# A change to a kernel

A Trainium2 kernel in raw Bass. Each change is traced through the code before it is run; then its result is given, and at the end why.

## The inputs

From the reference program:

~~~python
D_MODEL = 1024
BATCH = 1
SEQ = 512
DEPTH = 2
N_EVEN = (DEPTH + 1) // 2
N_ODD = DEPTH // 2
D_FF = 256 * ((8 * D_MODEL // 3 + 255) // 256)
NORM_EPS = 1e-6
SC_WIDTH = D_MODEL // 2
SC_KERNEL = 3
ATT_HEAD_DIM = 64
ATT_HEADS = D_MODEL // 128
ATT_WIDTH = ATT_HEADS * ATT_HEAD_DIM
IDX_HEADS = D_MODEL // 128
IDX_DIM = ATT_HEAD_DIM
TOPK_MAX = 256
Q_BLOCK = 128
EV_MIX_WIDTH = SC_WIDTH + ATT_WIDTH
EV_PROJ = 3 * SC_WIDTH + 3 * ATT_WIDTH + IDX_HEADS * IDX_DIM + IDX_DIM + IDX_HEADS
DN_HEAD_DIM = 128
DN_HEADS = D_MODEL // 128
DN_WIDTH = DN_HEADS * DN_HEAD_DIM
DN_KERNEL = 4
CHUNK = 64
OD_PROJ = 4 * DN_WIDTH + 2 * DN_HEADS
ROPE_THETA = 500000.0
ROPE_DIM = ATT_HEAD_DIM // 4
kernel_name = "hybrid_conv_dsa_gdn_macaron"
_drawn_inputs = setup_inputs
def setup_inputs(seed: int = 0) -> dict:
    key = jax.random.key(seed)
    ks = jax.random.split(key, 16)
    f32 = jnp.float32
    def nrm(k, shape, fan_in):
        return jax.random.normal(k, shape, f32) * fan_in ** -0.5
    x = jax.random.normal(ks[0], (BATCH, SEQ, D_MODEL), f32)
    positions = jnp.broadcast_to(jnp.arange(SEQ, dtype=jnp.int32), (BATCH, SEQ))
    norm_gain = 1.0 + 0.02 * jax.random.normal(ks[1], (DEPTH, 3, D_MODEL), f32)
    ffn_w_gate = nrm(ks[2], (DEPTH, 2, D_MODEL, D_FF), D_MODEL)
    ffn_w_up = nrm(ks[3], (DEPTH, 2, D_MODEL, D_FF), D_MODEL)
    ffn_w_down = nrm(ks[4], (DEPTH, 2, D_FF, D_MODEL), D_FF)
    ev_w_in = nrm(ks[5], (N_EVEN, D_MODEL, EV_PROJ), D_MODEL)
    ev_conv_w = nrm(ks[6], (N_EVEN, SC_KERNEL, SC_WIDTH), SC_KERNEL)
    ev_w_out = nrm(ks[7], (N_EVEN, EV_MIX_WIDTH, D_MODEL), EV_MIX_WIDTH)
    od_w_in = nrm(ks[8], (N_ODD, D_MODEL, OD_PROJ), D_MODEL)
    od_conv_w = nrm(ks[9], (N_ODD, DN_KERNEL, 3 * DN_WIDTH), DN_KERNEL)
    od_a_log = jnp.log(jax.random.uniform(ks[10], (N_ODD, DN_HEADS), f32, 1.0, 16.0))
    dt = jnp.exp(jax.random.uniform(ks[11], (N_ODD, DN_HEADS), f32, math.log(1e-3), math.log(1e-1)))
    od_dt_bias = dt + jnp.log(-jnp.expm1(-dt))
    od_o_gain = 1.0 + 0.02 * jax.random.normal(ks[12], (N_ODD, DN_HEAD_DIM), f32)
    od_w_out = nrm(ks[13], (N_ODD, DN_WIDTH, D_MODEL), DN_WIDTH)
    final_gain = 1.0 + 0.02 * jax.random.normal(ks[14], (D_MODEL,), f32)
    return {"x": x, "positions": positions, "norm_gain": norm_gain,
            "ffn_w_gate": ffn_w_gate, "ffn_w_up": ffn_w_up, "ffn_w_down": ffn_w_down,
            "ev_w_in": ev_w_in, "ev_conv_w": ev_conv_w, "ev_w_out": ev_w_out,
            "od_w_in": od_w_in, "od_conv_w": od_conv_w, "od_a_log": od_a_log,
            "od_dt_bias": od_dt_bias, "od_o_gain": od_o_gain, "od_w_out": od_w_out,
            "final_gain": final_gain}
def setup_inputs(seed=0):
    import zlib
    import numpy as np
    out = dict(_drawn_inputs(seed))
    spreads = {}
    factors = {}
    for name, (base, spread) in spreads.items():
        noise = np.random.default_rng([zlib.crc32(name.encode()), seed]).standard_normal(out[name].shape)
        drawn = base * np.exp(spread * noise) if base else spread * noise
        out[name] = __import__('jax').numpy.asarray(drawn.astype(out[name].dtype))
    for name, factor in factors.items():
        out[name] = (out[name] * factor).astype(out[name].dtype)
    return out
~~~

## The kernel

This version passes the check below. Parts that the changes do not touch are left out, as marked.

~~~python
from contextlib import ExitStack
import numpy as np
import concourse.bass as bass
from concourse import mybir
F32 = mybir.dt.float32
F32R = mybir.dt.float32r
I32 = mybir.dt.int32
ALU = mybir.AluOpType
ACT = mybir.ActivationFunctionType
P = 128
D = 1024
T = 512
KT = D // P
TT = T // P
DFF = 2816
FT = DFF // P
HALF = FT // 2
NFFN = 4
EPS = 1e-6
HEADS = 8
HD = 64
TOPK = T // 4
ROUNDS = TOPK // 8
LEVELS = 7
NEG = -3.0e38
MARK = -3.3e38
SPLIT = -3.15e38
EV_UNITS = [("ik", 0)] + [("iq", m) for m in range(4)] + [("k", m) for m in range(4)] + [("q", m) for m in range(4)] \
# ... lines 29 to 34 stand in the diff
F1_N, F1_S = EVO_N + KT, EVO_S + KT
F2_N, F2_S = F1_N + FFN_UNITS, F1_S + FFN_STEPS
OD_N, OD_S = F2_N + FFN_UNITS, F2_S + FFN_STEPS
# ... lines 38 to 41 left out
GU0, EV0 = 0, 2 * FT
# ... lines 43 to 50 left out
ALIGN = 256
BLK = 16
# ... lines 53 to 78 stand in the diff
def attention_slots():
    slots = len(EV_UNITS) * KT - ATT_SLOT - max(ATT_STEPS.values())
    out = {}
    for p in range(ATT_PAIRS):
        for step, at in ATT_STEPS.items():
            out.setdefault(ATT_SLOT + p * slots // ATT_PAIRS + at, []).append((step, p))
    for steps in out.values():
# ... lines 86 to 92 stand in the diff
CHAIN2 = {"new0": 2, "st0": 4, "ks1": 6, "new1": 8, "st1": 10, "ks2": 12, "new2": 14, "st2": 16, "ks3": 18, "new3": 20,
          "out": 22, "osquare": 23, "osum": 26, "orstd": 28, "fin": 31}
SLOT_0 = {"spread": 10, "decay": 14, "mask": 15, "tri": 16, "kk": 14, "amat": 17, "blocks": 18, "lvl5": 19, "qdec": 22, "lvl6": 23,
# ... lines 96 to 98 left out
FIRST = 12
BLK_TILE = 3
SP_BLOCKS, ACT_BLOCKS = range(5), range(5, BLOCKS)
def delta_slots():
    per = 3 * KT
    out = {}
    for g in range(HEADS):
        for behind, chain in ((2, CHAIN2), (1, CHAIN1)):
            for name, at in chain.items():
                slot = SLOT_0[name] if g == 0 and name in SLOT_0 else per * (g + behind) + FIRST + at
# ... lines 109 to 116 left out
TOKENS = T // 2
# ... lines 118 to 123 left out
STACKED = 16 * 4
# ... lines 125 to 131 left out
def pi_parts(value, count, bits=7):
    parts = []
    for _ in range(count):
        scale = 2.0 ** (np.floor(np.log2(value)) - bits + 1)
# ... lines 136 to 138 left out
def program(nc, A, out):
    with ExitStack() as ctx:
        def sem(name):
            return ctx.enter_context(nc.semaphore(name))
# ... lines 143 to 149 left out
        raw = sb("raw", [4, HALF * P])
# ... lines 151 to 157 left out
        rstd = sb("rstd", [T])
        hf = sb("hf", [2, T])
        const = {name: consts[:, i, :] for i, name in enumerate(CONSTS)}
# ... lines 161 to 180 left out
        ev = Plan()
        emix_hi, emix_lo = ev("emix_hi", [KT, T], F32R), ev("emix_lo", [KT, T], F32R)
        k_dup = ev("k_dup", [HEADS, 2, T], F32R)
        y_f = nc.alloc_sbuf_tensor_at("y_f", [P, 4, T], F32, offset=ev.at)
# ... lines 185 to 191 stand in the diff
        relu_s = sq
        probs = (silu_g, hf)
# ... lines 194 to 200 stand in the diff
        ev_conv = ev("ev_conv", [4, 3])
        def stack(kind, h):
            return (emix_hi, emix_lo)[h % 2][:, (0 if kind == "iq" else 4) + h // 2, :]
        od = Plan()
        omix_hi, omix_lo = od("omix_hi", [KT, T], F32R), od("omix_lo", [KT, T], F32R)
        o_n = nc.alloc_sbuf_tensor_at("o_n", [P, KT, T], F32, offset=region0 + KT * T * 4)
# ... lines 207 to 235 left out
        prod = nc.alloc_psum_tensor("prod", [P, 4, T], F32)
        misc = nc.alloc_psum_tensor("misc", [P, 4, T], F32)
# ... lines 238 to 241 left out
        def tiles(ap):
            return ap.rearrange("p (t c) -> p t c", t=TT)
# ... lines 244 to 250 left out
        hi_ready, lo_ready, unit_done, evac = sem("hi_ready"), sem("lo_ready"), sem("unit_done"), sem("evac")
# ... lines 252 to 254 left out
        ahi_ready, a_ready = sem("ahi_ready"), sem("a_ready")
        act_seq, dve_seq = sem("act_seq"), sem("dve_seq")
# ... lines 257 to 262 stand in the diff
        arcp_ready, probs_ready = sem("arcp_ready"), sem("probs_ready")
        rhi_ready, rlo_ready, stacked = sem("rhi_ready"), sem("rlo_ready"), [sem(f"stacked{i}") for i in range(2)]
# ... lines 265 to 288 left out
        def conv_dst(kind, h):
            return {"q": qc[:, h % 3, :], "k": kc[:, h % 3, :], "v": vc[:, h % 2, :]}.get(kind)
# ... lines 291 to 297 stand in the diff
        def _(sp):
            def load(n, src, i=0):
                if n >= 4:
                    sp.wait_ge(lo_ready, n - 3 + 4 * i)
                sp.dma_start(raw[:, n % 4, 0:unit_width(n)], src).then_inc(raw_in[n % 4], 16)
            def ffn_loads(f, first=0):
# ... lines 304 to 306 left out
                with sp.Fori(1, 2 * FT // 4) as i:
                    for u in range(4):
                        row = i * 4 + (row0 + u)
# ... lines 310 to 312 left out
                with sp.Fori(0, 2 * KT // 4) as i:
                    for u in range(4):
                        n = n0 + 2 * FT + u
                        row = i * 4 + (f * 2 * KT + u)
                        sp.wait_ge(lo_ready, i * 4 + (n - 3))
                        sp.dma_start(raw[:, n % 4, :],
                                     A["wd"][bass.ds(row, 1)].rearrange("a p c -> (a p) c")).then_inc(raw_in[n % 4], 16)
            sp.dma_start(x[:, 0, :], A["x"][:, 0, :]).then_inc(x_in[0], 16)
            sp.dma_start(raw[:, 0, 0:HALF0], A["w8"][GU_ROW[0]][:, 0:HALF0]).then_inc(half_in[0], 16)
            sp.dma_start(x[:, 1, :], A["x"][:, 1, :]).then_inc(x_in[1], 16)
            sp.dma_start(raw[:, 0, HALF0:KT * P], A["w8"][GU_ROW[0]][:, HALF0:KT * P]).then_inc(raw_in[0], 16)
            for k in range(2, KT):
                sp.dma_start(x[:, k, :], A["x"][:, k, :]).then_inc(x_in[k], 16)
            sp.dma_start(raw[:, 1, 0:HALF0], A["w8"][GU_ROW[0] + 1][:, 0:HALF0]).then_inc(half_in[1], 16)
            sp.dma_start(raw[:, 1, HALF0:KT * P], A["w8"][GU_ROW[0] + 1][:, HALF0:KT * P]).then_inc(raw_in[1], 16)
            load(2, A["w8"][GU_ROW[0] + 2])
            load(3, A["w8"][GU_ROW[0] + 3])
            sp.dma_start(consts[:], A["consts"]).then_inc(consts_in, 16)
            sp.dma_start(hf[:, 1, :].bitcast(I32), A["pos"].broadcast_to([P, T])).then_inc(ev_in, 16)
            ffn_loads(0, 4)
            for u in range(4):
                load(EV_N + u, A["w8"][EV0 + u])
            sp.wait_ge(evac, FFN_STEPS)
            sp.dma_start(ev_conv[:], A["ev_conv"]).then_inc(conv_in, 16)
            for u in range(4, len(EV_UNITS) + KT):
                load(EV_N + u, A["w8"][EV0 + u])
                v = u - STACK_LAG
                if 1 <= v < len(EV_UNITS) and EV_UNITS[v][0] in ROPED:
                    kind, m = EV_UNITS[v]
                    pair = split_hl[v % 2]
                    sp.wait_ge(rlo_ready, v + 1)
                    for e in range(2):
                        rows_e = slice(HD * e, HD * e + HD)
                        for half in range(2):
                            rows_h = slice(HD * half, HD * half + HD)
                            if kind == "k":
                                sp.dma_start(k_dup[rows_h, 2 * m + e].bitcast(F32), pair[rows_e, :, :])\
                                    .then_inc(stacked[v % 2], 16)
                            else:
                                sp.dma_start(stack(kind, 2 * m + e)[rows_h].bitcast(F32), pair[rows_e, half, :])\
                                    .then_inc(stacked[v % 2], 16)
# ... lines 354 to 395 left out
        def _(pe):
            def unit(n, bank, k0, acts, first, last, i=0, between=None, wait_k=None):
                pe.wait_ge(lo_ready, n + 1 + 4 * i)
                tiles_n = unit_width(n) // P
                for k in range(tiles_n):
                    if wait_k is not None:
                        wait_k(k)
                    hi, lo = acts(k0 + k)
                    wh = w_hi[:, n % 2, k * P:(k + 1) * P]
                    wl = w_lo[:, n % 2, k * P:(k + 1) * P]
                    pe.matmul(bank, wh, hi, start=first and k == 0, stop=False)
                    pe.matmul(bank, wh, lo, start=False, stop=False)
                    ins = pe.matmul(bank, wl, hi, start=False, stop=last and k == tiles_n - 1)
                    if k == tiles_n - 1:
                        ins.then_inc(unit_done, 1)
                    if between is not None:
                        between(k)
# ... lines 413 to 465 left out
            def ffn_pe(f):
                n0, s0 = FFN_AT[f]
                def pairs(i, first):
                    for u in range(4):
# ... lines 470 to 472 left out
                        bank = prod[:, 2 * (s % 2) + u % 2, :]
# ... lines 474 to 492 left out
            def out_pe(n0, s0, order, acts, wait_k):
                def part(m, cut):
                    bank = prod[:, 2 * ((s0 + m) % 2), :]
# ... lines 496 to 514 left out
                for m in range(2, KT):
                    bank_free(s0 + m)
                    unit(n0 + m, prod[:, 2 * ((s0 + m) % 2), :], 0, acts, True, True)
            pe.wait_ge(zeroed, 1)
            for _ in range(WARM):
# ... lines 520 to 563 stand in the diff
                b, j = p // PAIRS, p % PAIRS
                if p == 0:
                    pe.wait_ge(roped, N_SIDE)
                    pe.wait_ge(stacked[0], 6 * STACKED)
                    pe.wait_ge(stacked[1], 6 * STACKED)
# ... lines 569 to 604 left out
            for u in range(len(EV_UNITS)):
# ... lines 606 to 610 left out
                def between(k, u=u):
                    if u == 1 and k == 0:
                        square_sum(1)
                    for step, q in att_slots.get(u * KT + k, []):
# ... lines 615 to 621 stand in the diff
            ffn_pe(1)
            ffn_pe(2)
            def prep_pe(j):
                if j == 3:
                    pe.wait_ge(evac, OD_S + 1)
# ... lines 627 to 641 left out
            M = [tiles(misc[:, i, :]) for i in range(4)]
# ... lines 643 to 731 left out
            for u in range(len(OD_UNITS)):
# ... lines 733 to 737 left out
                def between(k, u=u):
                    slot = (u - 1) * KT + k
# ... lines 740 to 756 left out
            for c in range(2):
                bank = prod[:, 2 * (s_last % 2) + c, 0:TOKENS]
# ... lines 759 to 773 left out
        def _(act):
            seq = [0]
            def link(ins):
                seq[0] += 1
                ins.then_inc(act_seq, 1)
                act.wait_ge(act_seq, seq[0])
# ... lines 780 to 805 left out
            def ffn_act(f):
                n0, s0 = FFN_AT[f]
                def pair(i, tail=False, peeled=False):
                    for u in range(4):
# ... lines 810 to 817 left out
                        if u % 2 == 1:
                            act.wait_ge(a_scaled, FT * f + u // 2 + 1 + 2 * sem_i)
                            dst = a_hi[:, jj, :] if jj is not None else \
# ... lines 821 to 859 left out
            split(EV_N + 2)
            norm(1)
# ... lines 862 to 875 stand in the diff
                if step == "logits":
# ... lines 877 to 897 left out
                elif step == "values":
# ... lines 899 to 903 left out
                    if b == TT - 1:
                        act.wait_ge(y_taken, p + 1)
                        act.activation(emix_hi[:, 4 + j, :], y_f[:, j, :], ACT.Copy).then_inc(att_hi, 1)
            for u in range(1, len(EV_UNITS) + 1):
                kind, m = EV_UNITS[u - 1]
# ... lines 909 to 920 stand in the diff
                        hi_of = ik_dup[:, 0, :] if kind == "ik" else pair[:, 0, :].bitcast(F32R)
                        act.activation(hi_of, pair[:, 1, :], ACT.Copy).then_inc(rhi_ready, 1)
# ... lines 923 to 929 left out
            def prep_act(j):
                if j == 4:
                    act.wait_ge(ba_tok_in, 1)
                    act.activation(beta[:], ba_tok[:, :, 0:HEADS], ACT.Exp, scale=-1.0).then_inc(gate_exp, 1)
# ... lines 934 to 940 left out
            M = [tiles(misc[:, i, :]) for i in range(4)]
            X = [tiles(prod[:, i, :]) for i in (1, 3)]
            def stage_act(g, name):
# ... lines 944 to 948 left out
                elif name == "decay":
# ... lines 950 to 958 left out
                    row = g_b if g else M[3]
# ... lines 960 to 1011 left out
            for u in range(1, len(OD_UNITS) + 1):
                kind, h = OD_UNITS[u - 1]
                dst = conv_dst(kind, h)
                for k in range(KT):
                    slot = (u - 1) * KT + k
# ... lines 1017 to 1049 left out
        def _(dve):
            seq = [0]
            def link(ins):
                seq[0] += 1
                ins.then_inc(dve_seq, 1)
                dve.wait_ge(dve_seq, seq[0])
# ... lines 1056 to 1097 left out
            def ffn_dve(f):
                n0, s0 = FFN_AT[f]
                def pair(i, tail=False, head=False):
                    for u in range(4):
# ... lines 1102 to 1118 left out
                        else:
# ... lines 1120 to 1127 left out
                            if tail:
                                hi, dst = a_hi[:, FT - 2 + u // 2, :], a_lo[:, FT - 2 + u // 2, :]
                            else:
                                hi, dst = (t[:, bass.ds(i * 2 + u // 2, 1), :].rearrange("p a c -> p (a c)")
# ... lines 1132 to 1154 left out
            dve.memset(rstd[:], 0.0).then_inc(zeroed, 1)
            for k in range(2):
                a = slice(k * HALF0, (k + 1) * HALF0)
                dve.wait_ge((half_hi, hi_ready)[k], 1)
                ins = dve.tensor_tensor(w_lo[:, 0, a], raw[:, 0, a], w_hi[:, 0, a].bitcast(F32), ALU.subtract)
                ins.then_inc((half_lo, lo_ready)[k], 1)
            for k in range(KT):
# ... lines 1162 to 1191 stand in the diff
                    dve.wait_ge(rot_done, 1)
# ... lines 1193 to 1198 stand in the diff
                    dve.tensor_tensor(ik, ik, ubuf[:], ALU.add).then_inc(roped, 1)
                    link(dve.tensor_tensor(cosT[:], cosT[:], rstd[:], ALU.mult))
# ... lines 1201 to 1212 stand in the diff
                if step == "logits":
# ... lines 1214 to 1221 left out
                    dve.tensor_scalar(amax_n[:], amax[:], -1.0, None, ALU.mult).then_inc(masked, 1)
                elif step == "scale":
                    dve.wait_ge(exp_done, p + 1)
                    dve.reciprocal(arcp[:], asum[:]).then_inc(arcp_ready, 1)
                elif step == "mix" and b == TT - 1:
                    dve.wait_ge(att_hi, j + 1)
                    dve.tensor_tensor(emix_lo[:, 4 + j, :], y_f[:, j, :], emix_hi[:, 4 + j, :].bitcast(F32), ALU.subtract)\
                        .then_inc(att_ready, 1)
# ... lines 1230 to 1256 stand in the diff
                        dve.tensor_tensor(act_f[:, m % 2, :], cbuf[:], bank, ALU.mult).then_inc(evac, 1)
# ... lines 1258 to 1273 stand in the diff
                    dve.wait_ge(evac, EV_S + u + 1)
                    dve.tensor_tensor(act_f[:, m % 2, :], act_f[:, m % 2, :], rstd[:], ALU.mult).then_inc(y_conv, 1)
                elif kind == "b" and k == 5:
                    dve.wait_ge(emhi, m + 1)
# ... lines 1278 to 1292 stand in the diff
                residual(m, EVO_S + m, EVO_N + m + 1, 1.0)
                lo(2, m)
# ... lines 1295 to 1326 left out
            M = [tiles(misc[:, i, :]) for i in range(4)]
# ... lines 1328 to 1339 left out
                        ins = dve.tensor_tensor_reduce(diag[:, t, :], M[0][:, t, :], const["ident"], 1.0, EPS,
                                                       ALU.mult, ALU.add, rk2[:, t:t + 1])
# ... lines 1342 to 1397 left out
            def od_finish(u, k):
                kind, h = OD_UNITS[u]
                bank = prod[:, 2 * ((OD_S + u) % 2), :]
                if k == 0:
# ... lines 1402 to 1405 left out
                    dst = {"ba": hf[:, 0, :], "z": hf[:, h % 2, :]}.get(kind, pre)
# ... lines 1407 to 1418 left out
                elif kind in "qkv" and k in TAP_SLOTS:
                    dst = conv_dst(kind, h)
# ... lines 1421 to 1431 left out
            for u in range(1, len(OD_UNITS) + 1):
                for k in range(KT):
                    slot = (u - 1) * KT + k
# ... lines 1435 to 1443 left out
            bank = 2 * ((F3_S + FT + KT - 1) % 2)
# ... lines 1445 to 1457 left out
        def _(pool):
            def same(m):
                return m.unsqueeze(1).broadcast_to([P, TT, P])
            def mask(l):
                pool.tensor_tensor(b_lvl[l], a_mat[:], same(const[f"level{l}"]), ALU.mult).then_inc(b_made, 1)
            def add_squares(r):
                for m in range(1, KT - (r == 6)):
# ... lines 1465 to 1468 left out
                    pool.tensor_tensor(sq_acc[:], a, sq[:, m % 2, :], ALU.add).then_inc(acc_done, 1)
                    pool.wait_ge(acc_done, ACCS * r + m)
            for m in range(1, KT // 2):
                pool.wait_ge(sq_ready, m + 1)
                a = sq0[:, 0, :] if m == 1 else sq_acc[:]
# ... lines 1474 to 1479 stand in the diff
                    if n == POOL_UNIT:
                        pool.wait_ge(lo_ready, EV_N + n)
                    pool.wait_ge(hi_ready, EV_N + n + 1)
                    w = slice(0, KT * P)
                    pool.tensor_tensor(w_lo[:, (EV_N + n) % 2, w], raw[:, (EV_N + n) % 4, w],
                                       w_hi[:, (EV_N + n) % 2, w].bitcast(F32), ALU.subtract).then_inc(lo_ready, 1)
                if EV_UNITS[v][0] == "ik":
                    pool.wait_ge(rhi_ready, 1)
                    pool.tensor_tensor(ik_dup[:, 1, :], split_hl[0][:, 1, :], ik_dup[:, 0, :].bitcast(F32), ALU.subtract)\
                        .then_inc(rlo_ready, 1)
                elif EV_UNITS[v][0] in ROPED:
                    pool.wait_ge(rhi_ready, v + 1)
# ... lines 1492 to 1497 stand in the diff
                if name == "tri":
                    pool.wait_ge(dec_exp, g + 1)
                    if g >= 2:
                        pool.wait_ge(gram_used, 2 * (g - 1))
                    pool.tensor_tensor(dec_t[:, g % 2], dec[:], same(const["tri"]), ALU.mult).then_inc(dec_ready, 1)
# ... lines 1503 to 1509 left out
                        pool.tensor_copy(rows[:], const["block_eye"][:, 0:BLK].unsqueeze(1).broadcast_to([P, TT, BLK]))\
# ... lines 1511 to 1538 left out
            for slot in sorted(od_slots):
                for g, name in od_slots[slot]:
                    stage_pool(g, name)
            for r in (5, 6):
                add_squares(r)
# ... lines 1544 to 1559 stand in the diff
        s = 2 ** (l - 1)
        c[f"level{l}"] = (i // (2 * s) == j // (2 * s)) & (i // s % 2 == 1) & (j // s % 2 == 0)
    return np.ascontiguousarray(np.stack([np.asarray(c[n], np.float32) for n in CONSTS], axis=1))
# ... lines 1563 to 1569 stand in the diff
    from concourse.bass_utils import run_bass_kernel_spmd
    (x, positions, norm_gain, ffn_w_gate, ffn_w_up, ffn_w_down, ev_w_in, ev_conv_w, ev_w_out, od_w_in, od_conv_w,
     od_a_log, od_dt_bias, od_o_gain, od_w_out, final_gain) = (np.asarray(a) for a in (
         x, positions, norm_gain, ffn_w_gate, ffn_w_up, ffn_w_down, ev_w_in, ev_conv_w, ev_w_out, od_w_in, od_conv_w,
         od_a_log, od_dt_bias, od_o_gain, od_w_out, final_gain))
    def unit(w, cols):
        u = np.zeros((w.shape[0] // P, P, P), w.dtype)
        at = 0
        for lo, n in cols:
            u[:, :, at:at + n] = w[:, lo:lo + n].reshape(-1, P, n)
            at += n
        return u.transpose(1, 0, 2).reshape(P, -1)
    w8 = np.empty((ROWS8, P, KT * P), x.dtype)
    wd = np.empty((NFFN * 2 * KT, P, HALF * P), x.dtype)
    for f in range(NFFN):
        gate, up, down = (w[f // 2, f % 2] for w in (ffn_w_gate, ffn_w_up, ffn_w_down))
        for j in range(FT):
            w8[GU_ROW[f] + 2 * j] = unit(gate, [(j * P, P)])
            w8[GU_ROW[f] + 2 * j + 1] = unit(up, [(j * P, P)])
# ... lines 1589 to 1597 stand in the diff
    for m in range(KT):
        w8[EVO0 + m] = unit(ev_w_out[0], [(m * P, P)])
        w8[ODO0 + m] = unit(od_w_out[0], [(m * P, P)])
# ... lines 1601 to 1619 left out
~~~

## The check

Each version is built for the chip and then run in the instruction-level simulator with its race detector on. The run must end, and the outputs must be finite and agree with the reference within bounds. A version can fail by a data race, a semaphore race, a deadlock, NaN or inf, wrong values, a read of memory that it has not written, or a refusal by the build. The simulator fills memory that was never written with NaN and refuses most reads of bytes that still belong to an earlier tile.

## Change 1, to the kernel above

~~~diff
--- before.py
+++ after.py
@@ -29,6 +29,7 @@
     + [("v", m) for m in range(4)] + [(w, m) for m in range(4) for w in "cxb"]
 OD_UNITS = [("ba", 0)] + [(w, h) for h in range(HEADS) for w in "kqv"] + [("z", h) for h in range(HEADS)]
 ROPED = ("iq", "k", "q")
+V_FIRST = EV_UNITS.index(("v", 0))
 FFN_UNITS, FFN_STEPS = 2 * FT + 2 * KT, FT + KT
 EV_N, EV_S = FFN_UNITS, FFN_STEPS
 EVO_N, EVO_S = EV_N + len(EV_UNITS), EV_S + len(EV_UNITS)
@@ -53,26 +54,30 @@
 BLOCKS = P // BLK
 LOW = 4
 UPPER = range(LOW + 1, LEVELS + 1)
-CONSTS = ["ident", "ones", "tri", "neg_future", "rot", "dup", "dup_rot", "block", "block_eye"] + [f"level{l}" for l in UPPER]
+CONSTS = ["ident", "ones", "tri", "neg_future", "dup", "dup_rot", "block", "block_eye"] + [f"level{l}" for l in UPPER]
 def unit_width(n):
     for n0, _ in FFN_AT:
         if n0 + 2 * FT <= n < n0 + FFN_UNITS:
             return HALF * P
     return KT * P
 PAIRS = HEADS // 2
+IDX_ORDER = [(1, 0), (1, 1), (2, 0), (1, 2), (2, 1), (1, 3), (2, 2), (2, 3), (3, 0), (3, 1), (3, 2), (3, 3)]
+IDX_FROM, IDX_PLACES, ADD_PLACES = 5, (2, 5), (6, 7)
+TOP_PLACES = {8: (2, 4), 9: (2, 4), 10: (2, 4), 11: (1, 2, 4), 12: (1, 2, 4), 13: (2, 4, 7), 14: (1, 2, 4, 5, 7),
+              15: (1, 2, 4, 5, 7), 16: (1, 2, 4, 5, 7), 17: (1, 2, 4, 5, 7), 18: (2, 5, 7), 19: (2, 7), 20: (2, 7),
+              21: (2, 7), 22: (2, 7), 23: (5,), 24: (5,)}
 def ev_extras():
-    idx = [("idx", b, j) for b in range(1, TT) for j in range(PAIRS)]
-    top = [("top", b, r) for b in range(1, TT) for r in range(ROUNDS)]
-    out = {}
-    for u in range(len(EV_UNITS)):
-        for k in (3, 6):
-            if u >= 7 and idx:
-                out[u * KT + k] = [idx.pop(0)]
-        for k in (2, 4, 5, 7) if 14 <= u < 18 else (2, 5, 7):
-            if u >= 9 and top:
-                out[u * KT + k] = [top.pop(0)]
-    assert not idx and not top
-    return out
+    index, add, top = {}, {}, {}
+    for i, pair in enumerate(IDX_ORDER):
+        u = IDX_FROM + i // 2
+        index[u * KT + IDX_PLACES[i % 2]] = pair
+        add[u * KT + ADD_PLACES[i % 2]] = pair
+    rounds = [(b, r) for b in range(1, TT) for r in range(ROUNDS)]
+    for u, places in TOP_PLACES.items():
+        for k in places:
+            top[u * KT + k] = rounds.pop(0)
+    assert not rounds
+    return index, add, top
 POOL_UNIT = 4
 ATT_SLOT = 17 * KT + 7
 ATT_STEPS = {"logits": 0, "scale": 3, "turn": 7, "values": 10, "mix": 12}
@@ -86,7 +91,6 @@
         steps.sort(key=lambda e: e[1])
     return out
 STACK_LAG = 5
-SCORE_LAG = 3
 CHAIN1 = {"spread": -22, "decay": -18, "mask": -17, "tri": -15, "kk": -14, "amat": -13, "blocks": -11, "lvl5": -9,
           "qdec": -6, "lvl6": -5, "rows": -4, "rk": 4, "cv": 5, "gram": 6, "intra": 8, "kdec": 9, "lvl7": 6, "turn": 12, "y5": 14, "t5": 16,
           "y6": 18, "t6": 20, "y7": 22, "t7": 24}
@@ -185,7 +189,7 @@
         cosT, sinT = ev("cosT", [T]), ev("sinT", [T])
         ik_dup = ev("ik_dup", [2, T], F32R)
         vtok = ev("vtok", [TT, 4, P])
-        roped_in = hf
+        turned_in, swapped = hf[:, 0, :], hf[:, 1, :]
         cbuf, ubuf = ev("cbuf", [T]), sq_acc
         score3 = ev("score3", [T])
         score = {1: raw[:, 0, KT * P:KT * P + 2 * P], 2: raw[:, 1, KT * P:KT * P + 3 * P], 3: score3[:]}
@@ -194,7 +198,8 @@
         split_hl = (silu_g, act_f)
         probsT = ev("probsT", [2, TT, P])
         relu_of = (sq[:], probsT[:].rearrange("p e t c -> p e (t c)"))
-        w_idx = ev("w_idx", [TT, HEADS])
+        w_idx, rstd_tok = ev("w_idx", [TT, HEADS]), ev("rstd_tok", [TT])
+        rstd_2 = cosT
         top8 = ev("top8", [8])
         amax, asum = ev("amax", [2]), ev("asum", [2])
         amax_n, arcp = ev("amax_n", [2]), ev("arcp", [2])
@@ -257,6 +262,7 @@
         ev_in, conv_in, od_in = sem("ev_in"), sem("conv_in"), sem("od_in")
         ang_ready, trig_ready = sem("ang_ready"), sem("trig_ready")
         rot_done, roped = sem("rot_done"), sem("roped")
+        sine_ready, swap_in, swap_zero, r2_ready = sem("sine_ready"), sem("swap_in"), sem("swap_zero"), sem("r2_ready")
         idx_mm, relu_done, idx_added = sem("idx_mm"), sem("relu_done"), sem("idx_added")
         y_conv, emhi, emix_ready = sem("y_conv"), sem("emhi"), sem("emix_ready")
         logit_mm, masked, exp_done = sem("logit_mm"), sem("masked"), sem("exp_done")
@@ -291,7 +297,7 @@
         def conv_channel(kind, h):
             return "qkv".index(kind) * HEADS + h
         block = ctx.enter_context(nc.Block())
-        extras = ev_extras()
+        index_at, add_at, top_at = ev_extras()
         att_slots = attention_slots()
         od_slots = delta_slots()
         @block.sync
@@ -520,44 +526,38 @@
                 pe.matmul(misc[:, 3, 0:TOKENS], rstd[:, 0:P], rstd[:, 0:TOKENS], start=True, stop=True)
             ffn_pe(0)
             def idx_pe(b, j):
-                p = (b - 1) * PAIRS + j
+                p = IDX_ORDER.index((b, j))
                 if p == 0:
                     pe.wait_ge(rlo_ready, 1)
-                    pe.wait_ge(stacked[0], 2 * STACKED)
-                    pe.wait_ge(stacked[1], 2 * STACKED)
                 else:
                     pe.wait_ge(relu_done, p)
+                pe.wait_ge(stacked[(j + 1) % 2], STACKED * (j // 2 + 1))
                 w = (b + 1) * P
                 for e in range(2):
                     for part in range(2):
                         ins = pe.matmul(misc[:, 1 + e, 0:w], stack("iq", 2 * j + e)[:, b * P:(b + 1) * P],
                                         ik_dup[:, part, 0:w], start=part == 0, stop=part == 1)
                 ins.then_inc(idx_mm, 1)
-            def ev_extra_pe(slot):
-                for kind, b, j in extras.get(slot, []):
-                    if kind == "idx":
-                        idx_pe(b, j)
             def ev_side_pe(u):
                 kind, m = EV_UNITS[u]
                 if kind == "ik":
                     pe.wait_ge(evac, EV_S + 1)
                     pe.wait_ge(rstd_ready, 2)
-                    pe.matmul(misc[:, 0, :], const["dup"], roped_in[:, 0, :], start=True, stop=True)
-                    pe.matmul(misc[:, 1, :], const["dup_rot"], roped_in[:, 0, :], start=True, stop=True)
+                    pe.matmul(misc[:, 0, :], const["dup"], turned_in, start=True, stop=True)
+                    pe.matmul(misc[:, 1, :], const["dup_rot"], turned_in, start=True, stop=True)
                     for t in range(TT):
-                        ins = pe.matmul(misc[:, 2, t * HEADS:(t + 1) * HEADS], roped_in[:, 0, t * P:(t + 1) * P],
-                                        const["ident"][:, HD:HD + HEADS], start=True, stop=True)
+                        pe.matmul(misc[:, 2, t * HEADS:(t + 1) * HEADS], turned_in[:, t * P:(t + 1) * P],
+                                  const["ident"][:, HD:HD + HEADS], start=True, stop=True)
+                    for t in range(TT):
+                        at = TT * HEADS + t
+                        ins = pe.matmul(misc[:, 2, at:at + 1], rstd[:, t * P:(t + 1) * P], const["ident"][:, 0:1],
+                                        start=True, stop=True)
                     ins.then_inc(rot_done, 1)
-                elif kind in ROPED:
-                    pe.wait_ge(evac, EV_S + u + 1)
-                    pe.wait_ge(roped, u)
-                    pe.matmul(misc[:, 0, :], const["rot"], roped_in[:, u % 2, :], start=True, stop=True)\
-                        .then_inc(rot_done, 1)
                 elif kind == "v":
                     pe.wait_ge(evac, EV_S + u + 1)
                     pe.wait_ge(roped, u)
                     for t in range(TT):
-                        ins = pe.transpose(misc[:, 0, t * P:(t + 1) * P], roped_in[:, u % 2, t * P:(t + 1) * P],
+                        ins = pe.transpose(misc[:, 0, t * P:(t + 1) * P], hf[:, u % 2, t * P:(t + 1) * P],
                                            const["ident"])
                     ins.then_inc(rot_done, 1)
             def att_logits(p):
@@ -615,7 +615,8 @@
                         att_pe(step, q)
                     if k == (7 if u <= 2 else 3):
                         ev_side_pe(u - 1)
-                    ev_extra_pe(u * KT + k)
+                    if u * KT + k in index_at:
+                        idx_pe(*index_at[u * KT + k])
                 unit(EV_N + u, prod[:, 2 * (s % 2), :], 0, h_act, True, True, between=between)
             out_pe(EVO_N, EVO_S, (0, 1, 2, 4, 5, 6, 7, 3), lambda k: (emix_hi[:, k, :], emix_lo[:, k, :]),
                    lambda k: pe.wait_ge(emix_ready, k + 1) if k < 4 else pe.wait_ge(att_ready, k - 3))
@@ -862,14 +863,35 @@
             act.wait_ge(ang_ready, 1)
             for i in range(2):
                 act.activation((sinT, cosT)[i][:], hf[:, i, :], ACT.Sin).then_inc(trig_ready, 1)
-            def ev_extra_act(slot):
-                for kind, b, j in extras.get(slot, []):
-                    if kind == "idx":
-                        p, w = (b - 1) * PAIRS + j, (b + 1) * P
-                        act.wait_ge(idx_mm, p + 1)
-                        if p >= 2:
-                            act.wait_ge(idx_added, 2 * (p - 1))
-                        act.activation(relu_of[p % 2][:, :, 0:w], misc[:, 1:3, 0:w], ACT.Relu).then_inc(relu_done, 1)
+            def idx_act(b, j):
+                p, w = IDX_ORDER.index((b, j)), (b + 1) * P
+                act.wait_ge(idx_mm, p + 1)
+                if p >= 2:
+                    act.wait_ge(idx_added, 2 * (p - 1))
+                act.activation(relu_of[p % 2][:, :, 0:w], misc[:, 1:3, 0:w], ACT.Relu).then_inc(relu_done, 1)
+            def swap_act(v):
+                act.wait_ge(sine_ready, v)
+                act.wait_ge(roped, v)
+                if v == 1:
+                    act.wait_ge(swap_zero, 1)
+                for x1, x2 in ((0, 1), (1, 0)):
+                    act.dma_start(swapped[x1:P:8], turned_in[x2:P:8]).then_inc(swap_in, 16)
+            def v_act(v, k):
+                m = EV_UNITS[v][1]
+                if k == 0:
+                    act.wait_ge(unit_done, EV_N + v + 1)
+                    act.wait_ge(evac, EV_S + v)
+                    if m < 2:
+                        act.wait_ge(roped, V_FIRST)
+                    else:
+                        act.wait_ge(rot_done, m)
+                    act.activation(hf[:, v % 2, :], prod[:, 2 * ((EV_S + v) % 2), :], ACT.Copy).then_inc(evac, 1)
+                elif k == 5:
+                    act.wait_ge(rot_done, m + 2)
+                    for t in range(TT):
+                        ins = act.activation(vtok[:, t, m, :], misc[:, 0, t * P:(t + 1) * P], ACT.Copy,
+                                             scale=rstd_tok[:, t:t + 1])
+                    ins.then_inc(roped, 1)
             def att_act(step, p):
                 b, j = p // PAIRS, p % PAIRS
                 w = (b + 1) * P
@@ -909,12 +931,17 @@
                 for k in range(KT):
                     for step, q in att_slots.get(u * KT + k, []):
                         att_act(step, q)
+                    if kind == "v":
+                        v_act(u - 1, k)
                     if k == 0 and u > 1:
                         split(EV_N + u + 1)
+                    if k == 1 and kind in ROPED:
+                        swap_act(u - 1)
                     if k == 3 and kind == "b":
                         act.wait_ge(y_conv, m + 1)
                         act.activation(emix_hi[:, m, :], act_f[:, m % 2, :], ACT.Copy).then_inc(emhi, 1)
-                    ev_extra_act(u * KT + k)
+                    if u * KT + k in index_at:
+                        idx_act(*index_at[u * KT + k])
                     if k == KT - 1 and (kind == "ik" or kind in ROPED):
                         act.wait_ge(roped, u)
                         pair = split_hl[(u - 1) % 2]
@@ -1162,30 +1189,28 @@
                 lo(0, k)
             split(1)
             ffn_dve(0)
-            def ev_extra_dve(items):
-                for kind, b, j in items:
-                    w = (b + 1) * P
-                    sc = score[b][:, 0:w]
-                    if kind == "idx":
-                        p = (b - 1) * PAIRS + j
-                        dve.wait_ge(relu_done, p + 1)
-                        for e in range(2):
-                            wcol = w_idx[:, b, 2 * j + e:2 * j + e + 1]
-                            rel = relu_of[p % 2][:, e, 0:w]
-                            if j == 0 and e == 0:
-                                ins = dve.tensor_scalar(sc, rel, wcol, None, ALU.mult)
-                            else:
-                                ins = dve.scalar_tensor_tensor(sc, rel, wcol, sc, ALU.mult, ALU.add)
-                            ins.then_inc(idx_added, 1)
-                            dve.wait_ge(idx_added, 2 * p + e + 1)
-                        if j == PAIRS - 1:
-                            last = score[b][:, b * P:w]
-                            link(dve.tensor_tensor(last, last, const["neg_future"], ALU.add))
+            def idx_dve(b, j):
+                p, w = IDX_ORDER.index((b, j)), (b + 1) * P
+                sc = score[b][:, 0:w]
+                dve.wait_ge(relu_done, p + 1)
+                for e in range(2):
+                    wcol = w_idx[:, b, 2 * j + e:2 * j + e + 1]
+                    rel = relu_of[p % 2][:, e, 0:w]
+                    if j == 0 and e == 0:
+                        ins = dve.tensor_scalar(sc, rel, wcol, None, ALU.mult)
                     else:
-                        link(dve.max(top8[:], sc))
-                        link(dve.match_replace(sc, top8[:], sc, MARK))
-                        if j == ROUNDS - 1:
-                            link(dve.tensor_scalar(sc, sc, SPLIT, NEG, ALU.is_gt, ALU.mult))
+                        ins = dve.scalar_tensor_tensor(sc, rel, wcol, sc, ALU.mult, ALU.add)
+                    ins.then_inc(idx_added, 1)
+                    dve.wait_ge(idx_added, 2 * p + e + 1)
+                if j == PAIRS - 1:
+                    last = score[b][:, b * P:w]
+                    link(dve.tensor_tensor(last, last, const["neg_future"], ALU.add))
+            def top_dve(b, rnd):
+                sc = score[b][:, 0:(b + 1) * P]
+                link(dve.max(top8[:], sc))
+                link(dve.match_replace(sc, top8[:], sc, MARK))
+                if rnd == ROUNDS - 1:
+                    link(dve.tensor_scalar(sc, sc, SPLIT, NEG, ALU.is_gt, ALU.mult))
             def ev_side_dve(u):
                 kind, m = EV_UNITS[u]
                 if kind == "ik":
@@ -1193,6 +1218,7 @@
                     dve.wait_ge(trig_ready, 2)
                     dve.tensor_scalar(w_idx[:].rearrange("p t h -> p (t h)"), misc[:, 2, 0:TT * HEADS],
                                       float((HEADS * HD) ** -0.5), None, ALU.mult)
+                    dve.tensor_copy(rstd_tok[:], misc[:, 2, TT * HEADS:TT * HEADS + TT])
                     dve.tensor_tensor(ubuf[:], misc[:, 1, :], sinT[:], ALU.mult)
                     ik = split_hl[0][:, 1, :]
                     link(dve.tensor_tensor(ik, misc[:, 0, :], cosT[:], ALU.mult))
@@ -1201,12 +1227,9 @@
                     link(dve.tensor_tensor(sinT[:], sinT[:], rstd[:], ALU.mult))
                 elif kind in ROPED:
                     dst = split_hl[u % 2][:, 1, :]
-                    dve.wait_ge(rot_done, u + 1)
+                    dve.wait_ge(swap_in, 32 * u)
                     dve.wait_ge(evac, EV_S + u + 1)
-                    dve.tensor_tensor(dst, dst, misc[:, 0, :], ALU.add).then_inc(roped, 1)
-                elif kind == "v":
-                    dve.wait_ge(rot_done, u + 1)
-                    dve.tensor_copy(vtok[:, :, m, :], tiles(misc[:, 0, :])).then_inc(roped, 1)
+                    dve.tensor_tensor(dst, dst, swapped, ALU.add).then_inc(roped, 1)
             def att_dve(step, p):
                 b, j = p // PAIRS, p % PAIRS
                 w = (b + 1) * P
@@ -1230,27 +1253,27 @@
             def ev_finish(u, k):
                 kind, m = EV_UNITS[u]
                 bank = prod[:, 2 * ((EV_S + u) % 2), :]
-                if k == 0:
+                if k == 0 and kind != "v":
                     dve.wait_ge(unit_done, EV_N + u + 1)
                     if u == 0:
                         dve.wait_ge(rstd_ready, 2)
-                    if kind in ("ik", "iq", "k", "q", "v"):
-                        if u < 2:
-                            dve.wait_ge(trig_ready, 2)
+                        dve.wait_ge(trig_ready, 2)
+                        dve.tensor_tensor(turned_in, bank, rstd[:], ALU.mult).then_inc(evac, 1)
+                    elif kind in ROPED:
+                        if u == 1:
+                            dve.wait_ge(rot_done, 1)
+                        elif u == 2:
+                            dve.wait_ge(rlo_ready, 1)
                         else:
-                            dve.wait_ge(rot_done, u - 1)
-                            dve.wait_ge(roped, u - 1)
-                        if kind in ROPED:
-                            if u == 2:
-                                dve.wait_ge(rlo_ready, 1)
-                            elif u >= 3:
-                                dve.wait_ge(stacked[u % 2], STACKED * ((u - 1) // 2))
-                            dve.tensor_tensor(split_hl[u % 2][:, 1, :], bank, cosT[:], ALU.mult)
-                            dve.tensor_tensor(roped_in[:, u % 2, :], bank, sinT[:], ALU.mult).then_inc(evac, 1)
-                        else:
-                            dve.tensor_tensor(roped_in[:, u % 2, :], bank, rstd[:], ALU.mult).then_inc(evac, 1)
+                            dve.wait_ge(stacked[u % 2], STACKED * ((u - 1) // 2))
+                        dve.tensor_tensor(turned_in, bank, sinT[:], ALU.mult).then_inc(sine_ready, 1)
+                        dve.tensor_tensor(split_hl[u % 2][:, 1, :], bank, cosT[:], ALU.mult).then_inc(evac, 1)
                     elif kind == "c":
-                        dve.tensor_tensor(cbuf[:], bank, rstd[:], ALU.mult).then_inc(evac, 1)
+                        if m == 0:
+                            dve.wait_ge(r2_ready, 1)
+                            dve.wait_ge(evac, EV_S + u)
+                        dve.tensor_tensor(cbuf[:], bank, rstd_2[:], ALU.mult).then_inc(evac, 1)
+                        dve.wait_ge(evac, EV_S + u + 1)
                     elif kind == "x":
                         dve.tensor_tensor(ubuf[:], cbuf[:], bank, ALU.mult).then_inc(evac, 1)
                     else:
@@ -1258,16 +1281,13 @@
                 elif k == 1:
                     if u + 2 < POOL_UNIT:
                         split(EV_N + u + 2)
-                elif kind == "c" and k == 2:
-                    dve.wait_ge(evac, EV_S + u + 1)
-                    link(dve.tensor_tensor(cbuf[:], cbuf[:], rstd[:], ALU.mult))
                 elif kind == "x" and k == 2:
                     dve.wait_ge(evac, EV_S + u + 1)
                     if m == 0:
                         dve.wait_ge(conv_in, 16)
                     link(dve.tensor_scalar(cbuf[:], ubuf[:], ev_conv[:, m, 2:3], None, ALU.mult))
-                elif kind == "x" and k in (4, 6):
-                    j = k // 2 - 1
+                elif kind == "x" and k in (6, 7):
+                    j = k - 5
                     link(dve.scalar_tensor_tensor(cbuf[:, j:T], ubuf[:, 0:T - j], ev_conv[:, m, 2 - j:3 - j],
                                                   cbuf[:, j:T], ALU.mult, ALU.add))
                 elif kind == "b" and k == 2:
@@ -1278,15 +1298,17 @@
                     dve.tensor_tensor(emix_lo[:, m, :], act_f[:, m % 2, :], emix_hi[:, m, :].bitcast(F32), ALU.subtract)\
                         .then_inc(emix_ready, 1)
                     dve.wait_ge(emix_ready, m + 1)
-                elif k == (7 if u <= 1 else 5):
+                elif k == (7 if u <= 1 else 6) and (kind == "ik" or kind in ROPED):
                     ev_side_dve(u)
             for u in range(1, len(EV_UNITS) + 1):
                 for k in range(KT):
                     for step, q in att_slots.get(u * KT + k, []):
                         att_dve(step, q)
                     ev_finish(u - 1, k)
-                    ev_extra_dve([e for e in extras.get(u * KT + k - SCORE_LAG, []) if e[0] == "idx"])
-                    ev_extra_dve([e for e in extras.get(u * KT + k, []) if e[0] == "top"])
+                    if u * KT + k in add_at:
+                        idx_dve(*add_at[u * KT + k])
+                    if u * KT + k in top_at:
+                        top_dve(*top_at[u * KT + k])
             dve.wait_ge(lo_ready, EVO_N + 2)
             for m in range(KT):
                 split(EVO_N + m + 2)
@@ -1474,6 +1496,8 @@
                 pool.tensor_tensor(sq_acc[:], a, sq0[:, m, :], ALU.add).then_inc(acc_done, 1)
                 pool.wait_ge(acc_done, m)
             add_squares(1)
+            pool.wait_ge(trig_ready, 2)
+            pool.memset(swapped, 0.0).then_inc(swap_zero, 1)
             for u in range(1, len(EV_UNITS) + 1):
                 n, v = u + 1, u - 1
                 if n >= POOL_UNIT:
@@ -1492,6 +1516,8 @@
                     pair = split_hl[v % 2]
                     pool.tensor_tensor(pair[:, 1, :].bitcast(F32R), pair[:, 1, :], pair[:, 0, :], ALU.subtract)\
                         .then_inc(rlo_ready, 1)
+                    if v == V_FIRST - 1:
+                        pool.tensor_tensor(rstd_2[:], rstd[:], rstd[:], ALU.mult).then_inc(r2_ready, 1)
             for r in (2, 3, 4):
                 add_squares(r)
             def stage_pool(g, name):
@@ -1544,16 +1570,12 @@
 def shape_constants():
     i, j = np.indices((P, P))
     rot = np.zeros((P, P), np.float32)
-    half = HD // 8
-    for m in range(P):
-        if m % HD < half:
-            rot[m + half, m] = -1.0
-        elif m % HD < 2 * half:
-            rot[m - half, m] = 1.0
+    for n in range(HD // 8):
+        rot[8 * n + 1, 8 * n] = rot[8 * n, 8 * n + 1] = -1.0
     c = {
         "block": i // BLK == j // BLK, "block_eye": i % BLK == j,
         "ident": i == j, "ones": np.ones((P, P)), "tri": i <= j, "neg_future": np.where(j > i, NEG, 0.0),
-        "rot": rot, "dup": (i == j % HD) & (i < HD),
+        "dup": (i == j % HD) & (i < HD),
         "dup_rot": np.where(i < HD, np.tile(rot[:, :HD], (1, 2)), 0.0),
     }
     for l in UPPER:
@@ -1563,7 +1585,13 @@
 def rope_frequencies():
     f = np.float32(500000.0) ** (-np.arange(0, HD // 4, 2, dtype=np.float32) / np.float32(HD // 4))
     row = np.arange(P) % HD
-    return np.where(row < HD // 4, f[row % (HD // 8)], 0.0).astype(np.float32)[:, None]
+    sign = np.where(row % 8 == 0, 1.0, np.where(row % 8 == 1, -1.0, 0.0))
+    return (sign * f[row // 8]).astype(np.float32)[:, None]
+def head_order():
+    half, order = HD // 8, np.zeros(HD, np.int64)
+    order[0::8], order[1::8] = np.arange(half), np.arange(half, 2 * half)
+    order.reshape(-1, 8)[:, 2:] = np.arange(2 * half, HD).reshape(-1, 6)
+    return order
 def kernel(x, positions, norm_gain, ffn_w_gate, ffn_w_up, ffn_w_down, ev_w_in, ev_conv_w, ev_w_out,
            od_w_in, od_conv_w, od_a_log, od_dt_bias, od_o_gain, od_w_out, final_gain):
     import concourse.bacc as bacc
@@ -1589,9 +1617,12 @@
         for m in range(KT):
             for half in range(2):
                 wd[f * 2 * KT + 2 * m + half] = unit(down[half * HALF * P:(half + 1) * HALF * P], [(m * P, P)])
+    ev_in = ev_w_in[0].copy()
+    for first in [*range(3 * T, 5 * T, HD), *range(6 * T, 7 * T + HD, HD)]:
+        ev_in[:, first:first + HD] = ev_w_in[0][:, first + head_order()]
     at = {"b": 0, "c": T, "x": 2 * T, "q": 3 * T, "k": 4 * T, "v": 5 * T, "iq": 6 * T}
     for u, (kind, m) in enumerate(EV_UNITS):
-        w8[EV0 + u] = unit(ev_w_in[0], [(7 * T, HD + HEADS)] if kind == "ik" else [(at[kind] + m * P, P)])
+        w8[EV0 + u] = unit(ev_in, [(7 * T, HD + HEADS)] if kind == "ik" else [(at[kind] + m * P, P)])
     at = {"q": 0, "k": D, "v": 2 * D, "z": 3 * D}
     for u, (kind, h) in enumerate(OD_UNITS):
         w8[OD0 + u] = unit(od_w_in[0], [(4 * D, 2 * HEADS)] if kind == "ba" else [(at[kind] + h * P, P)])
~~~

### Trace

1. The diff, in order.
- `V_FIRST` = 13. With ik 0, iq 1-4, k 5-8, q 9-12, v 13-16 and c/x/b from 17, there are 29 units.
- `rot` leaves `CONSTS`. `ev_extras` returns three slot maps. `SCORE_LAG` goes.
- `turned_in`/`swapped` name hf[:,0]/hf[:,1]. `rstd_tok` is new, and `rstd_2 = cosT`.
- New semaphores are `sine_ready`, `swap_in`, `swap_zero` and `r2_ready`.
- PE: `idx_pe` waits per pair, the ik unit transposes rstd into misc bank 2, and roped units lose their matmul.
- ACT: swap DMAs, and evacuation of v into hf and `vtok`.
- DVE: idx/top split, rope by `swapped`, and c scaled once by `rstd_2`.
- Pool: memset of `swapped`, and `rstd_2` = rstd squared.
- Host: `rot`, frequency signs and column order.

2. Is the rotation still right? Row 8n holds x1 and row 8n+1 holds x2, with sine signs + and -. `turned_in` is x1 sin and -x2 sin. Swapped, row 8n receives -x2 sin and row 8n+1 receives x1 sin, which is the rotation. For ik, `rot[8n+1, 8n] = -1` gives -x2 times +sin, and `rot[8n, 8n+1] = -1` gives -x1 times -sin. Both agree. `row // 8` spans 0..7 for eight frequencies. `head_order` fills 8+8+48 = 64 entries. q, k, iq and ik are all permuted, so dot products keep their value. The angle reduction is left out.

3. Do the swap DMAs order correctly? Each unit issues two, 32 increments in all. `swap_act(v)` waits `roped` >= v, and that increment follows DVE's `wait_ge(swap_in, 32 * (v-1))` for v >= 2. Hence no two units' increments mix, and only full counts are awaited. DVE overwrites `turned_in` for u only after its own `ev_side_dve(u-1)` has passed swap_in. At u = 1 it waits `rot_done` 1 for PE's reads. Rows outside the pairs come from Pool's memset, after `trig_ready` 2 and before ACT's `wait_ge(swap_zero, 1)`. Partition step 8 lies in dim 0 of a DMA, and the unit step rule is stated for compute engines.

4. Index scores now start at u = 5, k = 2. iq unit j+1 lands on `stacked[(j+1)%2]`, four DMAs = 64. j = 0: [1] >= 64. j = 3: [0] >= 128. Could unit 3's increments meet unit 1's wait? DVE waits `stacked[1]` >= 64 before writing unit 3, so no. The SP stack for unit 1 is issued after load 6, which needs only `lo_ready` EV_N+3, so PE in unit 5 does not block it. p = 2 at u = 6, k = 2 needs `idx_added` 2, made by DVE at u = 5, k = 6. The last pair, p = 11, is computed at u = 10, k = 5 and added at k = 7.

5. Top rounds: the 16 rounds of block 1 take places 2,4 in u = 8..10 (6), three each in 11..13 (15), and the first of u = 14 (16). Block 1's last add is p = 5, at u = 7, k = 7, before u = 8. Block 2 takes the other 4 of u = 14 and 5 each at 15 and 16 (14), then 2 at u = 17. Block 3 takes 3 at 17, 3 at 18, 2 each at 19..22 (14), then 1 and 1, making 16.

6. v units: ACT waits `evac` >= EV_S+v before its own increment, and DVE at c0 waits EV_S+17, so increments stay ordered. v = 13 writes hf[:,1] after `roped` 13, when unit 12's add has read `swapped`. v = 15 waits `rot_done` 2, the transposes of v = 13. `roped` goes 14..17, and PE's `wait_ge(roped, u)` guards misc bank 0. The rstd column matmul gives rstd of token t*128+p in column 32+t. DVE copies it before `roped` 1.

7. Who else owns the bytes of `rstd_2`? `y_f` is placed with `offset=ev.at` directly before `cosT, sinT = ev(...)`, with no line between them. `Plan` is left out, but `ev.at` is used as its next address. y_f is 4*512*4 = 8192 bytes per partition; cosT 2048, sinT 2048 and ik_dup 4096 fill it exactly. So cosT lies on `y_f[:, 0, :]`. This was harmless while cosT died after unit 12. Now Pool writes the square there at v = 12, and c0..c3 read all of it.

8. Attention times: `slots` = 232-143-12 = 77, and p starts at 143 + p*77//16. `emix_hi[:, 4 + j, :]` is made from `y_f[:, j, :]` only at b = 3, so blocks b = 0..3 of j = 0 must be written by p = 0, 4, 8, 12. The write is in a left-out line. DVE's mix branch runs only at b = 3 and writes `emix_lo`, GpSimd cannot read PSUM, and ACT waits `y_taken` next to the gap. ACT is therefore the likely writer.
- c reads: unit 17 at slot 144, unit 20 at 168, unit 23 at 192, unit 26 at 216.
- j = 0 values steps: p = 0 at 153, p = 4 at 172, p = 8 at 191, p = 12 at 210.

9. Values: block 0 of y_f is written near slot 153. DVE's scale of p = 3 at slot 160 waits `exp_done` 4, which ACT makes at 157. c1's read at 168 therefore follows that write and takes attention output in place of rstd squared for tokens 0..127. That is wrong on this schedule, unless another fault stops the run first.

10. Is every read and write ordered? p = 4's write at 172 follows ACT's logits of p = 6 at 171, which should need DVE's `masked` signal made after the read at 168. For p = 8 the write is at 191 and c2's read is at 192. The preceding DVE attention work is logits p = 10 at 191, before the read; the next is scale p = 10 at 194. PE in unit 24 needs the bank last used by unit 22, not unit 23's evac. ACT's split of unit 25 concerns weights. No printed line makes the write of p = 8 wait for `dve.tensor_tensor(cbuf[:], bank, rstd_2[:], ALU.mult)`, or that read wait for the write. The engines synchronise only through semaphores, as the Trainium skill's big-picture page says. ACT's write of `y_f[:, 0, 256:384]` and DVE's read of the same bytes are unordered.

11. `cbuf` with taps moved to k = 6, 7: x multiplies at k = 0, and k = 2 rewrites cbuf after its evac wait. b reads at the next unit's k = 0, after the `link`s. This stays in order on DVE.

12. Ranking: the cosT/y_f overlap is the one fault. It should give wrong convolution outputs at the end, and an unordered write and read at slots 191 and 192. The race detector would report the latter during the run, before outputs are compared. The forecast is a data race, with wrong values next in likelihood.

Verdict before the run: it fails with a data race (chance of passing: 8 in 100).

### Result

The version read memory that it had not written, or went out of bounds.

~~~text
RuntimeError: Attempt to read data for sbuf tensor cosT_59 (id: 29) accessed memory that's potentially conflicting with
  - y_f_58 (line 188, 
~~~

## Trying a fix

Steps 7 and 9 found this fault. The refused read of `cosT_59` is the read of `rstd_2 = cosT`, and `y_f_58`, line 188, is the tile placed over it. The tool reports this tile conflict rather than the data race of step 10. The square needs bytes outside `y_f`.

~~~diff
--- before.py
+++ after.py
@@ -200,5 +200,5 @@
         relu_of = (sq[:], probsT[:].rearrange("p e t c -> p e (t c)"))
         w_idx, rstd_tok = ev("w_idx", [TT, HEADS]), ev("rstd_tok", [TT])
-        rstd_2 = cosT
+        rstd_2 = emix_lo[:, 3, :].bitcast(F32)
         top8 = ev("top8", [8])
         amax, asum = ev("amax", [2]), ev("asum", [2])
~~~

`emix_lo[:, 3, :]` adds no bytes. It holds iq head 7, last read by pair 11 in unit 10; `idx_mm` 12, then `roped` 13 and `rhi_ready` 13 put Pool's write after that. DVE reads it last for c3 at slot 216 and overwrites it for b3 at slot 237. The risks are an unprinted user of that slice and a later attention fault that the refusal hid. Neither shows in printed lines, so passing is likely. Chance of passing: 84 in 100.

The patched version was refused by the build.

~~~text
DOES NOT COMPILE: [INTERNAL_ERROR] [NCC_INLA001] Unhandled exception with message: === BIR verification failed ===
Reason: Instruction output is consumed by FP32r matmult I-1911 but is not rounded to FP32r
Instruction: I-11978
Opcode: TensorTensor
Instruction Source: (TensorTensor: I-11978)Source Kernel "kernel:"File "kernel.py",line 1520
Output index: 0
Argument AP:
Access Pattern: [[4096,128],[1,512]]
Offset: 1536
Memory Location: {emix_lo_56}@SB<0,153216>(128x16384)#Internal DebugInfo: <emix_lo_56||[128, 8, 512]>
[cut]
~~~

### A second try, on top of the first

The first fault's cause stands, but the patch fell short: the build refused its type before any simulation. Instruction I-11978, kernel.py line 1520, writes `{emix_lo_56}` at offset 1536 = 3*512 over 512 elements, so it is Pool's product into `rstd_2`. As plain F32 it enters a tensor that matmul I-1911 reads as FP32r. The bitcast retyped the access, but the memory location stayed `emix_lo`. Rounding the square to FP32r would cost accuracy, so an F32 tensor of its own is needed over those dead bytes. `y_f` already lies so over the F32R tensor `ik_dup` in the passing kernel. Right after `emix_lo`, `ev.at` marks its end, likely exactly; slots 3 to 7 are five of T*4 bytes, so slot 3 starts at `ev.at - 5 * T * 4`.

~~~diff
--- before.py
+++ after.py
@@ -185,4 +185,5 @@
         ev = Plan()
         emix_hi, emix_lo = ev("emix_hi", [KT, T], F32R), ev("emix_lo", [KT, T], F32R)
+        rstd_2 = nc.alloc_sbuf_tensor_at("rstd_2", [P, T], F32, offset=ev.at - 5 * T * 4)
         k_dup = ev("k_dup", [HEADS, 2, T], F32R)
         y_f = nc.alloc_sbuf_tensor_at("y_f", [P, 4, T], F32, offset=ev.at)
@@ -200,5 +201,4 @@
         relu_of = (sq[:], probsT[:].rearrange("p e t c -> p e (t c)"))
         w_idx, rstd_tok = ev("w_idx", [TT, HEADS]), ev("rstd_tok", [TT])
-        rstd_2 = emix_lo[:, 3, :].bitcast(F32)
         top8 = ev("top8", [8])
         amax, asum = ev("amax", [2]), ev("asum", [2])
~~~

Pool's output now belongs to `rstd_2`, which no matmul reads, so the FP32r rule should not apply. The bytes and their order are those of the first try: head 7 dead after unit 10, c3 read at slot 216, b3 write at slot 237. The risks are a conflict check that judges whole tensors instead of bytes, since other slots of `emix_lo` stay in use, and an attention fault not yet reached. Chance of passing: 80 in 100.

The patched version passed the check.

The run confirms that the square's own F32 tensor clears both the refused read and the build's objection, and that values agree; it was not run on a chip. The patch cures the fault, adding no wait and giving up no part of the change. The bytes' place rests on the left-out `Plan`, as the second try's "likely" says. That rounding would cost accuracy was not tested. The printed lines show no second place to mend.

## Why change 1 failed

The deciding rule comes from the check's text: the simulator "refuses most reads of bytes that still belong to an earlier tile". Before the change, the last reads of `cosT` were in the roped units, ahead of any attention; that alone protected the shared bytes.

The refused read is likely that of the second c unit, at slot 168, after the unprinted `y_f` write of pair 0. A chip would be harmed (not run): it has no such refusal, and the convolution would multiply by attention output.

The first patch met a rule of the build, given by its message for a TensorTensor: such an instruction's output that an FP32r matmul consumes must be rounded to FP32r. The two versions differ in the tensor that owns the same intended bytes, so the rule goes by the named tensor and not by the bytes alone. Whether it also compares slices is not shown: the message does not give the slice that I-1911 reads, and matmuls read slice 3 of `emix_lo` too. A separate F32 tensor has no such reader.

The trace in hindsight. Steps 7 to 9 reached the cause, and their numbers recount correctly. Step 9 then went wrong in naming the result "wrong on this schedule". It assumed that the read at 168 would return numbers, but `rstd_2` reads under the older name of bytes that had passed to `y_f`, which the simulator refuses.

Step 12 put the race at slots 191 and 192 first. By step 9's own chain, the read at 168 follows the write through `exp_done`, provided that ACT makes the unprinted write, as step 8 inferred. That conflict is ordered and comes earlier; the race was only possible. The message shows no race. The patched version lacks that suspected race as well, because its `rstd_2` shares no bytes with `y_f`.

To carry over. When a change gives a dead buffer a new use, look for every other tensor placed over any of its bytes and compare the writes to them with the new write and the new reads. If such a write is ordered after the new write and before a new read, expect this simulator to refuse the read before it compares any values.
